# A change to a kernel

A Trainium2 kernel in raw Bass. Each change is traced through the code before it is run; then its result is given, and at the end why.

## The inputs

From the reference program:

~~~python
D_MODEL = 1024
BATCH = 1
SEQ = 256
DEPTH = 2
FOURIER_WIDTH = D_MODEL // 2
FOURIER_GROUPS = 4
CONV_WIDTH = D_MODEL // 2
CONV_KERNEL = 31
HEAD_DIM = 64
N_Q_HEADS = D_MODEL // HEAD_DIM
N_KV_HEADS = N_Q_HEADS // 4
WINDOW = 128
BLOCK = 128
ROPE_THETA = 10000.0
N_EXPERTS = 16
EXPERT_FF = D_MODEL
CAPACITY_FACTOR = 2
EPS = 1e-6
N_EVEN = (DEPTH + 1) // 2
N_ODD = DEPTH // 2
F32 = jnp.float32
DEPTH_2 = 1
GRID_W = 64
CTX_LEN = 256
N_MIX_GROUPS = 4
D_GROUP = D_MODEL // N_MIX_GROUPS
D_MIX = N_MIX_GROUPS * D_GROUP
A_HEADS = 4
A_QK = 32
A_V = D_GROUP // A_HEADS
Q_BLOCK = 128
ROPE_BASE = 10000.0
B_HEADS = 4
B_DIM = D_GROUP // B_HEADS
WIN_R = 8
WIN_C = 16
POOL_SIZES = (2, 4, 8, 16)
POOL_CH = D_GROUP // len(POOL_SIZES)
HY_CH = D_GROUP
HY_ORDER = 2
HY_SHORT = 3
HY_BANDS = 16
HY_EMB = 1 + 2 * HY_BANDS
HY_HIDDEN = 64
HY_SIN_FREQ = 1.0
HY_MIN_DECAY = math.log(1e-2) / 1.5
HY_MAX_DECAY = math.log(1e-2) / 0.3
N_EXPERT_GROUPS = 4
TOPK_GROUPS = 1
TOP_K = 2
def setup_inputs(seed=0):
    out = dict(first_inputs(seed))
    for name, value in second_inputs(seed + 1).items():
        if name != "x":
            out[name + "_2"] = value
    return out
def setup_inputs(seed=0):
    import zlib
    import numpy as np
    out = dict(_drawn_inputs(seed))
    spreads = {}
    factors = {'mix_norm_g': 8.0,
     'ffn_norm_g': 3.786,
     'conv_b': 3.47,
     'conv_ln_g': 8.0,
     'conv_ln_b': 8.0,
     'attn_sink': 8.0,
     'router_b': 8.0,
     'b_rpb_2': 34.04,
     'a_lambda_2': 3.678,
     'pool_scale_2': 2.865}
    for name, (base, spread) in spreads.items():
        noise = np.random.default_rng([zlib.crc32(name.encode()), seed]).standard_normal(out[name].shape)
        drawn = base * np.exp(spread * noise) if base else spread * noise
        out[name] = jnp.asarray(drawn.astype(out[name].dtype))
    for name, factor in factors.items():
        out[name] = (out[name] * factor).astype(out[name].dtype)
    return out
~~~

## The kernel

This version passes the check below. Parts that the changes do not touch are left out, as marked.

~~~python
import numpy as np
import concourse.bass as bass
from concourse import mybir
from concourse.alu_op_type import AluOpType as ALU
from contextlib import ExitStack
# ... lines 6 to 11 stand in the diff
EPS = 1e-6
# ... lines 13 to 18 stand in the diff
    @property
    def sem(self):
        return self.eng.sem
# ... lines 22 to 32 left out
class Eng:
    def __init__(self, sem):
        self.sem, self.items, self.outer, self.last = sem, [], [], None
    def op(self, fn, after=()):
        t = Tok(self)
        after = flat(after)
        for a in after:
            a.used = True
# ... lines 41 to 46 stand in the diff
        self.outer.append(self.items)
        self.items = inner
    def end(self):
        self.items = self.outer.pop()
# ... lines 51 to 53 left out
        for fn, after, t in items:
# ... lines 55 to 62 left out
    def put(self, e, items, seen):
        for fn, after, t in items:
            if after is None:
# ... lines 66 to 68 left out
                with e.Else():
                    if k:
                        e.drain().then_inc(self.sem, k)
                continue
            for a in after:
# ... lines 74 to 80 stand in the diff
        return sum(self.size(t) if after is None else int(t.used) for _, after, t in items)
class Stream:
    def __init__(self, ring, sems):
        self.ring, self.sems = ring, sems
        self.loads, self.main = [], []
        self.zone(0, RING)
    def zone(self, lo, hi):
        self.lo, self.hi, self.at = lo, hi, lo
    def place(self, size):
        if self.at + size > self.hi:
            self.at = self.lo
        off = self.at
# ... lines 93 to 95 left out
    def load(self, src, *dims):
# ... lines 97 to 99 left out
        off, deps = self.place(size)
# ... lines 101 to 109 left out
        l = dict(off=off, size=size, src=src, ap=ap, deps=deps, gone=False, done=[],
                 tok=DTok(self.sems[n % ns], 16 * (n // ns + 1)))
# ... lines 112 to 114 left out
    def scratch(self, size):
        off, deps = self.place(size)
# ... lines 117 to 119 left out
    def side(self, dma):
        self.loads.append(dict(side=dma, gone=True))
    def queue(self, sp):
        for l in self.loads:
# ... lines 124 to 128 left out
            sp.op(lambda e, l=l: e.dma_start(out=l["ap"], in_=l["src"]).then_inc(l["tok"].sem, 16), after)
class Kit:
    def __init__(self, nc, ctx, I, out):
        self.nc, self.I, self.out = nc, I, out
        sem = lambda n: ctx.enter_context(nc.semaphore(n))
        self.newsem = sem
# ... lines 135 to 146 stand in the diff
        self.GATE = self.v(6144, 1024)
        self.ROWS = self.v(7168, 1536)
# ... lines 149 to 162 stand in the diff
            return f.rearrange("p (a b c) -> p a b c", a=dims[0], b=dims[1])
        if len(dims) == 4:
            return f.rearrange("p (a b c d) -> p a b c d", a=dims[0], b=dims[1], c=dims[2])
# ... lines 166 to 171 stand in the diff
            n *= d
        o = self.small_at
        self.small_at += n
        assert self.small_at <= self.A0, self.small_at
        return self.v(o, *dims)
    def bank(self, b, at=0, n=512):
        return self.PS[:, b * 512 + at:b * 512 + at + n]
    def mm(self, out, lhsT, rhs, start, stop, after=()):
        return self.pe.op(lambda e: e.matmul(out, lhsT, rhs, start=start, stop=stop, skip_group_check=True), after)
    def tr(self, out, in_, after=(), n=128):
        return self.pe.op(lambda e: e.transpose(out, in_, self.IDENT[0:n, 0:n]), after)
    def actf(self, out, in_, func, after=(), bias=0.0, scale=1.0, accum=None):
        return self.act.op(lambda e: e.activation(out, in_, func, bias=bias, scale=scale, accum_out=accum), after)
    def copy(self, eng, out, in_, after=()):
        if eng is self.act:
            return self.actf(out, in_, ACTF.Copy, after)
        return eng.op(lambda e: e.tensor_copy(out, in_), after)
    def tt(self, out, in0, in1, op, after=(), eng=None):
        return (eng or self.dve).op(lambda e: e.tensor_tensor(out, in0, in1, op), after)
    def ts(self, out, in0, s1, s2, op0, op1=ALU.bypass, after=(), accum=None, eng=None):
        if s2 is None:
            return (eng or self.dve).op(lambda e: e.tensor_scalar(out, in0, s1, None, op0, accum_out=accum), after)
        return (eng or self.dve).op(lambda e: e.tensor_scalar(out, in0, s1, s2, op0, op1, accum_out=accum), after)
    def stt(self, out, in0, s, in1, op0, op1, after=(), accum=None, eng=None):
        return (eng or self.dve).op(
            lambda e: e.scalar_tensor_tensor(out=out, in0=in0, scalar=s, in1=in1, op0=op0, op1=op1, accum_out=accum), after)
    def red(self, out, in_, op, after=()):
        return self.dve.op(lambda e: e.tensor_reduce(out, in_, AX.X, op), after)
    def dma(self, eng, out, in_, after=(), **kw):
        s = self.newsem(f"s_d{self.nsem}")
        self.nsem += 1
        eng.op(lambda e: e.dma_start(out=out, in_=in_, **kw).then_inc(s, 16), after)
# ... lines 204 to 206 left out
    def side(self, out, in_, after=()):
        s = self.newsem(f"s_d{self.nsem}")
        self.nsem += 1
        t = DTok(s, 16)
        self.dmas.append(t)
        self.w.side(lambda: self.sp.op(lambda e: e.dma_start(out=out, in_=in_).then_inc(s, 16), after))
        return t
def rsqrt(K, out, v, t, tmp=None):
    n = out.shape[1]
    r, a = tmp or (K.small(n), K.small(n))
    t = K.actf(r, v, ACTF.Sqrt, [t])
    t = K.dve.op(lambda e: e.reciprocal(r, r), [t])
    t = K.tt(a, r, r, ALU.mult, [t])
    t = K.tt(a, a, v, ALU.mult, [t])
    t = K.ts(a, a, -0.5, 1.5, ALU.mult, ALU.add, after=[t])
    return K.tt(out, r, a, ALU.mult, [t])
def stats(K, after, junk, X=None):
    X = K.X if X is None else X
    ss, rs = K.small(2), K.small(2)
    t0 = K.actf(junk[:, 0, :], X[:, 0, :], ACTF.Square, after, accum=ss[:, 0:1])
    t1 = K.dve.op(lambda e: e.tensor_tensor_reduce(junk[:, 1, :], X[:, 1, :], X[:, 1, :], 1.0, 0.0,
                                                   ALU.mult, ALU.add, ss[:, 1:2]), after)
    t2 = K.ts(ss, ss, 1.0 / D, EPS, ALU.mult, ALU.add, [t0, t1])
    return rs, rsqrt(K, rs, ss, t2)
def normalise(K, rs, t, free, X=None, out=None):
    X, out = K.X if X is None else X, K.XN if out is None else out
    a = K.actf(out[:, 0, :], X[:, 0, :], ACTF.Copy, [t, free], scale=rs[:, 0:1])
    b = K.ts(out[:, 1, :], X[:, 1, :], rs[:, 1:2], None, ALU.mult, after=[t, free])
    return [a, b]
def turn_xn(K, banks, after, free, XN=None):
    XN = K.XN if XN is None else XN
    out = []
    for c in range(8):
        for i in range(2):
            b = banks[c // 2]
            t = K.tr(K.bank(b, (c % 2) * 256 + i * 128, 128), XN[:, i, c::8], (after + [free]) if c == 0 else [])
        out.append(t)
    return out
def affine_ht(K, banks, turned, A, B, after, HT=None):
    HT = K.HT if HT is None else HT
    out = []
    for c in range(8):
        src = K.bank(banks[c // 2], (c % 2) * 256, 256)
        if (c // 2) % 2 == 0:
            t = K.ts(HT[:, c, :], src, A[:, c:c + 1], B[:, c:c + 1], ALU.mult, ALU.add, [turned[c | 1], after])
        else:
            t = K.actf(HT[:, c, :], src, ACTF.Identity, [turned[c | 1], after], bias=B[:, c:c + 1], scale=A[:, c:c + 1])
        out.append(t)
    return out
def ada_cols(K, rows, q, bank, after, at=0, row=0):
# ... lines 257 to 268 left out
def shift_scale(K, psum, gcol, t):
    A, B = K.small(8), K.small(8)
# ... lines 271 to 276 stand in the diff
               ("cc", 8), ("lng", 4), ("lnb", 4), ("rw0", 128), ("rw1", 128), ("rw2", 128), ("rb0", 16), ("rb1", 16),
               ("rb2", 16), ("sink", 16), ("inv", 32),
# ... lines 279 to 282 left out
def col(K, n):
    o, w = COL[n]
    return K.COLS[:, o:o + w]
def start(K):
    I = K.I
    K.CPAD = K.a(0, 8, 32)
    c = K.side(K.COLS[:, 0:NCOL], I["cols"][:, :])
# ... lines 290 to 296 stand in the diff
               K.side(K.SMALLC[0:1, 1024:1536], I["conv_b"][:, :])]
    K.t_x, K.t_cols = x, c
    z = K.pool.op(lambda e: e.memset(K.ROWS[:, :], 0.0))
    K.z_rows = z
# ... lines 301 to 303 left out
    K.cond = cond
    K.t_cpad = K.copy(K.dve, K.CPAD[:, :, 0], cond[:, 0:8], [s, z2])
    K.t_cond = s
# ... lines 307 to 340 left out
    I = K.I
    K.t_bias00 = ada_bias(K, "adab00", 0, 768, [K.z_rows])
    K.t_bias01 = ada_bias(K, "adab01", 768, 768, [K.z_rows])
    K.l_ada00 = load_ada(K, 0, 0, "ss")
    K.l_c0 = K.w.load(I["cst0"][:, :], 3328)
    w = I["fc_w_in"].rearrange("o (p c) n -> p (o c) n", c=8)
    K.l_fin = [K.w.load(w[:, 2 * i:2 * i + 2, :], 2, 1536) for i in range(4)]
    K.l_ada00g = load_ada(K, 0, 0, "g")
    w = I["fc_w_out"].rearrange("o (c p) n -> p (o c) n", p=128)
    K.l_fout = [K.w.load(w[:, 4 * i:4 * i + 4, :], 4, 1024) for i in range(2)]
    K.l_ada01 = load_ada(K, 0, 1, "all")
def phase0(K):
    I = K.I
# ... lines 354 to 358 left out
    KC, KS = K.a(256, 2, 512), K.a(1280, 2, 512)
    UF, GLU, SIG = K.a(2304, 2, 512), K.a(3328, 2, 512), K.a(4352, 2, 512)
    YC, YS, T = K.a(5376, 2, 512), K.a(6400, 2, 512), K.a(7424, 2, 512)
# ... lines 362 to 367 left out
    rs, t = stats(K, K.t_x, K.XN)
# ... lines 369 to 372 left out
        dst = (KC if k < 2 else KS)[:, k % 2, :]
# ... lines 374 to 377 left out
    turned = turn_xn(K, [2, 3, 4, 5], n + [tk], None)
# ... lines 379 to 382 left out
    tr = K.tt(rows[:, 0:512], K.bank(0), rows[:, 0:512], ALU.add, [ta, adab00])
    ada_cols(K, rows, 0, 1, [tr, tk])
    t = ada_cols(K, rows, 1, 1, [], 8)
    A, B, tab = shift_scale(K, K.bank(1, 0, 16), col(K, "mix0"), t)
    ht = affine_ht(K, [2, 3, 4, 5], turned, A, B, tab)
# ... lines 388 to 439 left out
    tg = ada_g(K, K.l_ada00g, 6, [t_prod_read, K.t_cpad])
    for l in K.l_ada00g:
        l["done"] = [l["last"]]
    tr = K.tt(rows[:, 512:768], K.bank(6, 0, 256), rows[:, 512:768], ALU.add, [tg])
# ... lines 444 to 454 left out
    tg = [K.copy(K.act, K.GATE[:, 512 * h:512 * h + 512], K.bank(2 + h), [t]) for h in range(2)]
# ... lines 456 to 464 left out
        st, mv, sd, rd = K.small(6), K.small(2), K.small(1), K.small(1)
# ... lines 466 to 478 left out
    xs = []
# ... lines 480 to 487 left out
    K.p0_free = cn + yc
# ... lines 489 to 501 left out
    t1 = K.tt(rows[:, 512:768], K.bank(banks[1], 0, 256), rows[:, 512:768], ALU.add)
    ada_cols(K, rows, 0, col_bank, [t0, t1])
    t = ada_cols(K, rows, 1, col_bank, [], 8)
    A, B, tab = shift_scale(K, K.bank(col_bank, 0, 16), gcol, t)
# ... lines 506 to 509 left out
def bc(ap, shape, axis):
    return ap.unsqueeze(axis).to_broadcast(list(shape))
# ... lines 512 to 523 left out
def choose(K, logits, t, rb):
    LG, AFF = K.a(6400, 2, 16), K.a(6432, 2, 16)
    mx, sm, rc = K.small(2), K.small(2), K.small(2)
    AT, WK, EQ, CE, SEL = [K.a(6656 + 256 * k, 256)[0:16, :] for k in range(5)]
# ... lines 528 to 530 left out
    t1 = K.dve.op(lambda e: e.memset(one, 1.0))
# ... lines 532 to 539 left out
        tp = K.tr(K.bank(1, 128 * i, 128)[0:16, :], AFF[:, i, :], [t])
    t = K.copy(K.dve, AT, K.bank(1, 0, 256)[0:16, :], [tp])
    src = AT
# ... lines 543 to 559 left out
    I = K.I
# ... lines 561 to 570 left out
def moe1(K, l, E, xs, ada, hooks):
    loads, rows, bias, pre = ada
    gcol = col(K, f"ffn{l}")
    rs, t = stats(K, xs, K.XN)
    n = normalise(K, rs, t, [])
    A, B, tab, t1 = modulate(K, loads, rows, bias, (0, 1), 1, gcol, pre)
    K.ada_last = t1
    tg, row_read = gate_of(K, rows, t1, (2, 3), xs)
    K.free[["adab11", "adab2b"][l]].append(row_read)
    turned = turn_xn(K, [4, 5, 6, 7], n + xs, None)
    ht = affine_ht(K, [4, 5, 6, 7], turned, A, B, tab)
    rw = col(K, f"rw{l}").rearrange("p (c e) -> p c e", c=8)
# ... lines 583 to 586 left out
    AFF, PV, t = choose(K, lg, t, col(K, f"rb{l}"))
    OH, OHG = K.a(4352, 2, 512), K.a(5376, 2, 512)
    for i in range(2):
        tp = K.pe.op(lambda e, i=i: e.transpose(K.bank(1, 256 + 16 * i, 16), PV[:, 128 * i:128 * i + 128], K.IDENT[0:16, 0:16]), [t])
    iota = bc(K.IOTA[:, 0:32], (128, 16, 32), 1)
    oh = []
# ... lines 593 to 599 left out
    XGT = K.a(256, 8, 512)
    def gather(g, banks, after):
        tt = []
        for c in range(8):
            for i in range(2):
                t = K.mm(K.bank(banks[c // 4], 128 * (c % 4), 128), K.XN[:, i, c::8], OH[:, i, 128 * g:128 * g + 128],
                         i == 0, i == 1, after if c == 0 and i == 0 else [])
            tt.append(t)
        o = []
        for c in range(8):
            dst, src = XGT[:, c, 128 * g:128 * g + 128], K.bank(banks[c // 4], 128 * (c % 4), 128)
            if c < 4:
                o.append(K.ts(dst, src, A[:, c:c + 1], B[:, c:c + 1], ALU.mult, ALU.add, [tt[c | 3]]))
            else:
                o.append(K.actf(dst, src, ACTF.Identity, [tt[c | 3]], bias=B[:, c:c + 1], scale=A[:, c:c + 1]))
        return [o[3], o[7]]
    SG, HID, HT2, YS = K.a(6400, 256), K.a(6656, 256), K.a(6912, 512), K.a(7424, 2, 512)
    g0 = gather(0, (4, 5), [oh[0], oh[1]] + ht)
    st = dict(gu=g0, hid=None, d=[None, None], m=None, s=None)
    xg = {0: g0}
    def up(e):
        w = E[e]
        lhs = lambda c: XGT[:, c, 32 * e:32 * e + 32]
        for k, n in enumerate("gu"):
            for c in range(8):
                ld = w[n][c // 4]
                for j in range(4):
                    t = K.mm(K.bank(4, 256 * k, 256)[32 * j:32 * j + 32, :], lhs(c), ld["ap"][:, c % 4, 256 * j:256 * j + 256],
                             c == 0, c == 7, ([ld["tok"]] if j == 0 else []) + (st["gu"] + xg[e // 4] if k == 0 and c == 0 and j == 0 else []))
                ld["done"] = [t]
        a = K.actf(SG, K.bank(4, 0, 256), ACTF.Silu, [t, st["hid"]])
        b = K.tt(HID, SG, K.bank(4, 256, 256), ALU.mult, [a, st["m"]])
        st["gu"], st["hid"] = [b], b
        return b
# ... lines 634 to 643 left out
        ys = []
# ... lines 645 to 662 left out
    more = []
# ... lines 664 to 673 left out
    xs = []
# ... lines 675 to 678 left out
    K.moe_free = [st["gu"], st["d"], st["m"], t]
# ... lines 680 to 682 left out
def reduced(K, out, x, t, tmp, after=()):
# ... lines 684 to 694 left out
    R = K.ROPE.rearrange("p (k i) (h d) -> p k i h d", k=2, h=2)
# ... lines 696 to 703 left out
    K.t_rope = [a, b, K.dve.last]
def loads_p1(K):
    I = K.I
    K.l_mask = K.w.load(I["mask1"][:, :], 512)
    w = I["attn_w_qkv"].rearrange("o (p c) n -> p (o c) n", c=8)
    K.l_qkv = [K.w.load(w[:, 2 * i:2 * i + 2, :], 2, 1536) for i in range(4)]
    w = I["attn_w_out"].rearrange("o (c p) n -> p (o c) n", p=128)
    K.l_wo = [K.w.load(w[:, 4 * i:4 * i + 4, :], 4, 1024) for i in range(2)]
    K.t_bias11 = ada_bias(K, "adab11", 768, 768, K.free["adab11"])
    K.l_ada11 = load_ada(K, 1, 1, "all")
def phase1(K, xs, mod):
    A, B, tab, t1 = mod
    rs, t = stats(K, xs, K.XN)
    n = normalise(K, rs, t, [])
    tg, row_read = gate_of(K, K.ROWS[:, 0:768], t1, (2, 3), [K.moe_free, xs])
    K.free["adab2a"].append(row_read)
    turned = turn_xn(K, [4, 5, 6, 7], n + [K.moe_free], None)
    ht = affine_ht(K, [4, 5, 6, 7], turned, A, B, tab)
# ... lines 722 to 724 left out
    QT, KT = K.a(1792, 8, 256), K.a(3840, 4, 256)
# ... lines 726 to 728 left out
    OT = K.HT
# ... lines 730 to 739 left out
    last = [None, None]
# ... lines 741 to 751 left out
        last[0] = r
# ... lines 753 to 771 left out
    for b in range(4):
        bank = [6, 7, 0, 1][b]
        for g in range(2):
            for i in range(2):
                j = 2 * b + g
                t = K.tr(K.bank(bank, 256 * g + 128 * i, 128), QR[:, i, 128 * j:128 * j + 128],
                         [qr[b // 2, 0], qr[b // 2, 1]] + ([ktc[b]] if b < 2 else vv))
        qtc.append(K.copy(K.act, QT[:, 2 * b:2 * b + 2, :].rearrange("p a b -> p (a b)"), K.bank(bank), [t]))
# ... lines 780 to 785 stand in the diff
        g, i = units[u]
# ... lines 787 to 793 left out
    def softmax(u):
# ... lines 795 to 801 stand in the diff
                h, j = 4 * g + 2 * k + par, 2 * par + k
                t = K.dve.op(lambda e, j=j, h=h, k=k, par=par: e.tensor_tensor_reduce(
                    p[:, j, :], K.bank(b + par, 256 * k, 256), mask[:, i, :], 0.125, sink[:, h:h + 1], ALU.add, ALU.max, m[:, j:j + 1]),
                    [S[u], turned_p.get(u - 2), K.l_mask["tok"], qr[1, 1]])
# ... lines 806 to 832 left out
        ot[u] = t
# ... lines 834 to 856 left out
    K.p1_free = [oc[7], soft[7], turned_p[7], ot[7]]
    return out
def next_mixer(K, free):
    K.mod1 = modulate(K, K.l_ada10, K.ROWS[:, 0:768], K.t_bias10, (4, 5), 4, col(K, "mix1"), free)
    return [K.mod1[2], K.mod1[3]]
def load_filters(K):
    K.l_filt = K.w.load(K.I["filt"][:, :], 3592)
def filters(K, free):
# ... lines 865 to 869 left out
    w1, w2, b1, b2 = f[0:33, 3456:3520], f[0:64, 3520:3584], f[0:64, 3584:3585], f[0:64, 3585:3586]
    H = K.HT[:, :, :].rearrange("p c n -> p (c n)").rearrange("p (i o d n) -> p i o d n", i=2, o=2, d=2)
    Hf = K.HT[:, :, :].rearrange("p c n -> p (c n)").rearrange("p (i n) -> p i n", i=2)
    XF = K.v(2048, 2048)
    arg, r, tmp = XF[0:64, 0:256], XF[0:64, 256:512], XF[0:64, 512:768]
    h1, h2 = XF[0:64, 768:1024], XF[0:65, 1024:1280]
# ... lines 876 to 895 left out
    R, ra, rb = K.a(8448, 512), K.a(8960, 512), K.a(4352, 512)
# ... lines 897 to 911 left out
    K.KH = XF.rearrange("p (k m n) -> p k m n", k=2, m=2)
# ... lines 913 to 919 left out
    K.t_kh = v
    return [v, t]
def load_ctx(K):
    I = K.I
    K.t_bias2a = K.side(K.ROWS[0:128:32, 0:512], I["adab2"][:, 0:512], [K.free["adab2a"]])
    K.t_bias2b = K.side(K.ROWS[1:128:32, 0:512], I["adab2"][:, 0:512], [K.free["adab2a"]])
    w = I["ada_w_2"].rearrange("o (p c) n -> p (o c) n", c=8)
    K.l_ada2a = [K.w.load(w[:, 2 * i:2 * i + 2, 0:2048], 2, 2048) for i in range(4)]
    K.l_ctx = K.w.load(I["ctx"].rearrange("(i p) n -> p i n", p=128), 2, 1024)
    K.hct = K.w.scratch(2048)
def context(K, free):
# ... lines 931 to 940 left out
    K.A2, K.B2, tab = shift_scale(K, K.bank(5, 0, 16), n1, tc)
    Ac, Bc, tabc = shift_scale(K, K.bank(5, 16, 16), n1, tc)
    K.t_ab2 = tab
    C = K.l_ctx["ap"]
    rs, u = stats(K, [K.l_ctx["tok"], K.t_kh], K.v(4096, 2, 1024), C)
    n = normalise(K, rs, u, [], C, C)
    turned = turn_xn(K, [4, 5, 6, 7], [n, tab, tabc, t], None, C)
    K.l_ctx["done"] = [turned[7]]
    K.HC = K.hct["ap"].rearrange("p (c n) -> p c n", c=8)
# ... lines 950 to 991 left out
def phase2(K, xs):
# ... lines 993 to 1000 left out
    QT = [K.a(5376, 2, 256), K.a(5888, 2, 256)]
    U = K.a(6400, 6, 258)
    VT, YC, YS, T = K.a(6400, 2, 256), K.a(6912, 2, 256), K.a(7424, 2, 256), K.a(7936, 2, 256)
# ... lines 1004 to 1069 left out
    def spectrum(o, src, b0, b1, after):
# ... lines 1071 to 1077 left out
        C, Q = [K.bank(b).rearrange("p (m n) -> p m n", m=2) for b in (b0, b1)]
# ... lines 1079 to 1134 left out
    ps = col(K, "pscale")
# ... lines 1136 to 1138 left out
    junk = K.small(32)
    t1 = K.dve.op(lambda e: e.tensor_tensor_reduce(junk, lamc[:, 0:32], lamc[:, 32:64], 1.0, 0.0, ALU.mult, ALU.add, l1))
    t2 = K.dve.op(lambda e: e.tensor_tensor_reduce(junk, lamc[:, 64:96], lamc[:, 96:128], 1.0, 0.0, ALU.mult, ALU.add, l2), [t1])
    t1 = K.actf(l1, l1, ACTF.Exp, [t1])
    t2 = K.actf(l2, l2, ACTF.Exp, [t2])
    t1 = K.tt(lam, l2, l1, ALU.subtract, [t1, t2])
    tl = K.ts(lam, lam, 0.8 - 0.6, None, ALU.subtract, after=[t1])
    P = [K.a(2304, 2, 512), K.a(3328, 2, 512)]
    AT = [K.a(6400, 4, 128), K.a(6912, 4, 128)]
# ... lines 1148 to 1153 stand in the diff
    ready = [[ra, va], [qb, kb, vb]]
    def score(u):
# ... lines 1156 to 1167 left out
        sc[u] = t
    def softmax(u):
# ... lines 1170 to 1176 stand in the diff
            t = K.ts(mx, mx, -SCA, None, ALU.mult, after=[t])
            for c in range(2):
                e = K.actf(p[:, c, :], K.bank(b + c), ACTF.Exp, [t, tt_.get(u - 2), bk], bias=mx[:, c:c + 1], scale=SCA, accum=sm[:, c:c + 1])
# ... lines 1180 to 1210 left out
    for u in range(16):
# ... lines 1212 to 1217 left out
        if u == 7:
            oa = after_a(K, ov[7], T, YS)
        if u >= 8:
            tm = modulate2(K, u - 8, (3, 5), [sfree[0], sfree[1]])
    K.l_bias["done"] = [soft[15]]
# ... lines 1223 to 1228 stand in the diff
        for j in range(2):
            for a in range(2):
                t = K.tr(K.bank(6 + k, 256 * j + 128 * a, 128), src[:, a, 128 * j:128 * j + 128], [dn, at[14], at[15]])
        mx.append(K.copy(K.act, AB[:, 2 * k:2 * k + 2, :], K.bank(6 + k).rearrange("p (j n) -> p j n", j=2), [t, y]))
# ... lines 1233 to 1250 left out
def after_a(K, t, SQ, AL):
    ss, r, g8 = K.small(8), K.small(8), K.small(64)
# ... lines 1253 to 1270 left out
def modulation2(K, banks, col_bank, t):
    rows = K.ROWS[:, 512:1536]
    t0 = K.tt(rows[:, 0:512], K.bank(banks[0]), rows[:, 0:512], ALU.add, [t, K.t_bias2])
    t1 = K.tt(rows[:, 512:1024], K.bank(banks[1]), rows[:, 512:1024], ALU.add)
    ada_cols(K, rows, 1, col_bank, [t0, t1])
    t = ada_cols(K, rows, 2, col_bank, [], 8)
    A, B, tab = shift_scale(K, K.bank(col_bank, 0, 16), col(K, "n2"), t)
    return A, B, tab, [t0, t1]
def gate_row(K, rows, q, t1, banks, after):
    t = ada_row(K, rows, q, banks, [t1, after])
    return [K.copy(K.act, K.GATE[:, 512 * h:512 * h + 512], K.bank(banks[h]), [t, after]) for h in range(2)], t
BIG = 1e30
def first_max(K, out, v, t, mx, cand, w):
    n = v.shape[2]
    t = K.red(mx, v, ALU.max, [t])
    t = K.tt(cand, v, bc(mx, (128, 2, n), 2), ALU.is_equal, [t])
# ... lines 1287 to 1294 stand in the diff
        for x in d:
# ... lines 1296 to 1309 stand in the diff
    sc = K.tt(SC, SC, bc(rc, (128, 2, 16), 2), ALU.mult, [t])
    t = K.tt(SEL, SC, bc(col(K, "rb2"), (128, 2, 16), 1), ALU.add, [sc])
    v = SEL.rearrange("p i (g n) -> p (i g) n", n=4)
# ... lines 1313 to 1315 left out
    c = K.tt(pr[:, :, 5:6], v[:, :, 0:1], v[:, :, 3:4], ALU.add)
    t = K.red(gs.rearrange("p i g -> p (i g)"), pr, ALU.max, [a, b, c])
# ... lines 1318 to 1327 stand in the diff
    t = K.mm(K.bank(1, 16, 16), tri, CH[:, 1, :], False, True)
    p = K.tt(PV, K.bank(1, 0, 32).rearrange("p (i n) -> p i n", i=2), CH, ALU.mult, [t])
    K.mm(K.bank(1, 64, 16), ones, CH[:, 0, :], True, False, [p])
# ... lines 1331 to 1337 left out
    WI = K.small(4).bitcast(I32)
    wi = K.copy(K.dve, WI[:, 0:3], word[:, 0:3], [t2])
    g = K.tt(G, SC, CH, ALU.mult, [ch, sc])
    g = K.red(sm, G, ALU.add, [g])
# ... lines 1342 to 1348 stand in the diff
    for e in range(16):
        d = {}
# ... lines 1351 to 1355 left out
        out.append(d)
    K.l_fg = K.w.load(I["final_g_2"][:, :], 1024)
# ... lines 1358 to 1389 stand in the diff
        if j:
            w = [K.ts(IOJ, iota[:, 0:64], 64.0 * j, None, ALU.add, after=[st["oh"][b], st["oh"][1 - b]])]
            io = IOJ
        for i in range(2):
# ... lines 1394 to 1501 stand in the diff
            xx = K.X[:, i, 512 * h:512 * h + 512]
            fin.append(K.stt(xx, xx, rs[:, i:i + 1], K.bank(4 + h), ALU.mult, ALU.mult, [t, tf]))
    return fin
def build(nc, I, out):
    with ExitStack() as ctx:
# ... lines 1507 to 1526 left out
        xs = phase0(K)
        hooks = {14: lambda free: next_mixer(K, free)}
        xs = moe1(K, 0, E0, xs, (K.l_ada01, K.ROWS[:, 768:1536], K.t_bias01, K.p0_free), hooks)
        xs = phase1(K, xs, K.mod1)
        hooks = {1: lambda free: filters(K, free), 13: lambda free: context(K, free), 14: lambda free: context_kv(K, free)}
        xs = moe1(K, 1, E1, xs, (K.l_ada11, K.ROWS[:, 768:1536], K.t_bias11, K.p1_free), hooks)
        xs, mod2 = phase2(K, xs)
        xs = moe2(K, E2, xs, mod2)
        finish(K, ctx, xs)
def finish(K, ctx, xs):
# ... lines 1537 to 1545 left out
    def _(e):
        K.pe.emit(e)
    @blk.scalar
    def _(e):
        K.act.emit(e)
    @blk.vector
    def _(e):
        K.dve.emit(e)
    @blk.gpsimd
    def _(e):
        K.pool.emit(e)
    @blk.sync
    def _(e):
# ... lines 1559 to 1565 left out
def constants():
# ... lines 1567 to 1577 left out
    cst0 = np.concatenate([two(fwd), two(csss), two(inv), cc], axis=1)
    lag = 15 - np.arange(31)
# ... lines 1580 to 1589 stand in the diff
    ang = ang.astype(np.float64).T
    cosT, sinT = [np.tile(np.concatenate([g, g], axis=0), (4, 1)) for g in (np.cos(ang), np.sin(ang))]
    perm = np.zeros((128, 128))
# ... lines 1593 to 1615 left out
def lay(x):
    a = dict(constants())
    cols = dict(mix0=x["mix_norm_g"][0], mix1=x["mix_norm_g"][1], ffn0=x["ffn_norm_g"][0], ffn1=x["ffn_norm_g"][1],
# ... lines 1619 to 1679 left out
~~~

## The check

Each version is built for the chip and then run in the instruction-level simulator with its race detector on. The run must end, and the outputs must be finite and agree with the reference within bounds. A version can fail by a data race, a semaphore race, a deadlock, NaN or inf, wrong values, a read of memory that it has not written, or a refusal by the build. The simulator fills memory that was never written with NaN and refuses most reads of bytes that still belong to an earlier tile. The race detector takes semaphore waits and drains, with what follows from them, as order. Queue order serves between TensorE's matmuls and transposes, except in the row-tile case below; on another engine it does not order a compute instruction's write after an earlier compute instruction's read, whatever the distance. It also counts as data races, when nothing orders them, two engines on one PSUM bank and 32-partition quadrant, reads included; two matmuls from different row tiles of one tiling mode into one bank and quadrant; and two Pool instructions in which different Q7 cores both read or both write the same 16 partitions, the cores being counted from each operand's start partition. A wait on an engine's compute instruction covers its earlier compute instructions. Most reads of SBUF or PSUM bytes last written under another tensor's name are refused, padding included.

## Change 1, to the kernel above

~~~diff
--- before.py
+++ after.py
@@ -6,6 +6,7 @@
 import math
 F32 = mybir.dt.float32
 I32 = mybir.dt.int32
+F32R = mybir.dt.float32r
 ACTF = mybir.ActivationFunctionType
 AX = mybir.AxisListType
 D = 1024
@@ -13,6 +14,7 @@
 RING = 32768
 PI = math.pi
 MAGIC = 12582912.0
+MASK = -4096
 class Tok:
     def __init__(self, eng):
         self.eng, self.used, self.value = eng, False, None
@@ -41,6 +43,8 @@
         self.items.append((fn, after, t))
         self.last = t
         return t
+    def wait(self, after):
+        self.op(None, after)
     def begin(self, cond):
         inner = []
         self.items.append((cond, None, inner))
@@ -74,7 +78,7 @@
                 if seen.get(a.sem.num, 0) < a.value:
                     e.wait_ge(a.sem, a.value)
                     seen[a.sem.num] = a.value
-            ins = fn(e)
+            ins = fn and fn(e)
             if t.used:
                 ins.then_inc(self.sem, 1)
     def size(self, items):
@@ -135,12 +139,15 @@
         self.pe, self.act, self.dve = Eng(sem("s_pe")), Eng(sem("s_act")), Eng(sem("s_dve"))
         self.pool, self.sp = Eng(sem("s_pool")), Eng(sem("s_sp"))
         self.ring = ctx.enter_context(nc.sbuf_tensor("ring", [128, RING], F32))
+        with nc.sbuf_tensor("rounded", [128, 20432], F32R) as self.FR:
+            pass
         self.AR = ctx.enter_context(nc.sbuf_tensor("arena", [128, 20432], F32))
         self.PS = ctx.enter_context(nc.psum_tensor("psum", [128, 4096], F32))
         self.w = Stream(self.ring, [sem(f"s_w{i}") for i in range(20)])
         self.nsem, self.dmas = 0, []
         self.free = dict(adab10=[], adab11=[], adab2a=[], adab2b=[])
-        self.small_at = 9824
+        self.FOUR = self.v(9930, 16)
+        self.small_at = 9946
         self.X = self.v(0, 2, 1024)
         self.XN = self.v(2048, 2, 1024)
         self.HT = self.v(4096, 8, 256)
@@ -149,14 +156,15 @@
         self.IDENT = self.v(8704, 128)
         self.RONE = self.v(8832, 128)
         self.IOTA = self.v(8960, 64)
-        self.COLS = self.v(9024, 800)
+        self.COLS = self.v(9024, 778)
+        self.ONES = self.v(9802, 128)
         self.ROPE = self.a(9472, 4, 64)
     A0 = 10496
-    def v(self, off, *dims):
+    def v(self, off, *dims, at=None):
         n = 1
         for d in dims:
             n *= d
-        f = self.AR[:, off:off + n]
+        f = (at or self.AR)[:, off:off + n]
         if len(dims) == 2:
             return f.rearrange("p (a b) -> p a b", a=dims[0])
         if len(dims) == 3:
@@ -166,6 +174,8 @@
         return f
     def a(self, off, *dims):
         return self.v(self.A0 + off, *dims)
+    def one_pass(self, off, *dims):
+        return self.v(off, *dims, at=self.FR)
     def small(self, *dims):
         n = 1
         for d in dims:
@@ -271,6 +281,46 @@
     a = K.stt(A, psum[:, 8:16], 1.0, gcol, ALU.add, ALU.mult, [t])
     b = K.copy(K.dve, B, psum[:, 0:8], [t])
     return A, B, [a, b]
+def router_columns(K, l, A, B, tab, RW, bank, after):
+    rw = col(K, f"rw{l}").rearrange("p (c e) -> p c e", c=8)
+    R = RW.rearrange("p (c e) -> p c e", c=8)
+    sh, sm, lbr = K.a(9728, 128), K.a(9856, 16), K.small(16)
+    z = K.pool.op(lambda e: e.memset(RW, 0.0), after)
+    t = K.tt(sh.rearrange("p (c e) -> p c e", c=8), rw, bc(B, (128, 8, 16), 2), ALU.mult, [tab, K.t_cols, after])
+    u = K.tt(R[:, :, 0:16], rw, bc(A, (128, 8, 16), 2), ALU.mult, [z])
+    t = K.red(sm, sh.rearrange("p (c e) -> p e c", c=8), ALU.add, [t])
+    t = K.mm(K.bank(bank, 0, 16), K.ONES, sm, True, True, [t, K.t_const, after])
+    t = K.tt(lbr, K.bank(bank, 0, 16), col(K, f"rb{l}"), ALU.add, [t]) if l < 2 else K.copy(K.dve, lbr, K.bank(bank, 0, 16), [t])
+    return R, lbr, [t, u]
+def columns_of_x(K, xs, banks, free):
+    x = [xs[0:2], xs[2:4]]
+    d, ss, rs = K.small(1), K.small(2), K.small(2)
+    K.actf(d, K.IDENT[:, 0:1], ACTF.Sqrt, [K.t_const])
+    junk = K.XN
+    q = [K.actf(junk[:, i, :], K.X[:, i, :], ACTF.Square, [x[i], free], accum=ss[:, i:i + 1]) for i in range(2)]
+    turned = []
+    for i in range(2):
+        for c in range(8):
+            b = banks[c // 2]
+            t = K.tr(K.bank(b, (c % 2) * 256 + i * 128, 128), K.X[:, i, c::8], [x[i], free] if c == 0 else [])
+            turned.append(t)
+    tc = []
+    for k in range(4):
+        dst = K.HT[:, 2 * k:2 * k + 2, :].rearrange("p c n -> p (c n)")
+        tc.append(K.copy(K.act if k == 3 else K.dve, dst, K.bank(banks[k]), [turned[9 + 2 * k], free]))
+    t = K.ts(ss, ss, 1.0 / D, EPS, ALU.mult, ALU.add, q)
+    return K.HT, tc, rs, rsqrt(K, rs, ss, t)
+def logits(K, LG, LT, cols, tc, rwa, lbr, rs, after, banks):
+    b0, b1 = banks
+    for c in range(8):
+        j = c % 4
+        t = K.mm(K.bank(b0, 0, 256)[32 * j:32 * j + 32, :], rwa[:, c, :], cols[:, c, :], c < 4, c >= 4, [tc[c // 2], after])
+    t = K.copy(K.dve, LT, K.bank(b0, 0, 256), [t])
+    for i in range(2):
+        u = K.mm(K.bank(b1, 16 * i, 16), LT[:, 128 * i:128 * i + 128], K.FOUR, True, True, [t])
+    for i in range(2):
+        t = K.stt(LG[:, i, :], K.bank(b1, 16 * i, 16), rs[:, i:i + 1], lbr, ALU.mult, ALU.add, [u, after])
+    return t
 COL = {}
 _at = 0
 for _n, _w in [("mix0", 8), ("mix1", 8), ("ffn0", 8), ("ffn1", 8), ("n1", 8), ("n2", 8), ("c", 8), ("c2", 8),
@@ -290,7 +340,7 @@
     x = [K.side(K.X[:, i, :], I["x"][128 * i:128 * i + 128, :]) for i in range(2)]
     K.POS = K.small(2).bitcast(I32)
     K.t_pos = K.side(K.POS, I["pos"][:, :])
-    K.t_const = K.side(K.v(8704, 320), I["const"][:, :])
+    K.t_const = [K.side(K.v(8704, 320), I["const"][:, 0:320]), K.side(K.v(9802, 144), I["const"][:, 320:464])]
     K.SMALLC = K.a(7424, 1536)
     K.l_t31 = [K.side(K.SMALLC[0:31, 0:512], I["t31"][:, :]),
                K.side(K.SMALLC[0:31, 512:1024], I["conv_w"][0, :, :]),
@@ -780,6 +830,7 @@
     sink = col(K, "sink")
     mask = K.l_mask["ap"].rearrange("p (i k) -> p i k", i=2)
     units = [(g, i) for g in range(4) for i in range(2)]
+    tiny = [[K.small(4) for _ in range(5)] for _ in range(2)]
     S, soft, turned_p, ptc, ot, oc = {}, {}, {}, {}, {}, {}
     s_free = {0: [qr[0, 0], qr[0, 1]], 1: [qr[1, 0], qr[1, 1]]}
     def score(u):
@@ -795,7 +846,7 @@
         g, i = units[u]
         b = 2 + 2 * (u % 2)
         p = P[u % 2]
-        m, nm, sm, ex, rd = K.small(4), K.small(4), K.small(4), K.small(4), K.small(4)
+        m, nm, sm, ex, rd = tiny[u % 2]
         mm_ = []
         for par in range(2):
             for k in range(2):
@@ -1148,6 +1199,7 @@
     SCA = 32.0 ** -0.5
     bias = K.l_bias["ap"].rearrange("p (i h n) -> p i h n", i=2, h=4)
     RB = K.small(8)
+    tiny = [[K.small(2) for _ in range(3)] for _ in range(2)]
     units = [(0, h, i) for h in range(4) for i in range(2)] + [(1, h, i) for h in range(4) for i in range(2)]
     sc, soft, tt_, at, ov = {}, {}, {}, {}, {}
     sfree = {0: [rope_done, pu, z, hz, va, bk, kb, ht], 1: [vb, pl, rt, va]}
@@ -1170,7 +1222,7 @@
         kind, h, i = units[u]
         b = 2 + 2 * (u % 2)
         p = P[u % 2]
-        mx, sm, rd = K.small(2), K.small(2), K.small(2)
+        mx, sm, rd = tiny[u % 2]
         if kind == 0:
             for c in range(2):
                 t = K.red(mx[:, c:c + 1], K.bank(b + c), ALU.max, [sc[u]])
@@ -1223,6 +1275,7 @@
     OB = T.rearrange("p a (h d) -> p (a h) d", d=64)
     ob = K.tt(OB, K.bank(1).rearrange("p (a n) -> p a n", a=8), bc(RB, (128, 8, 64), 2), ALU.mult, [ov[15], K.t_rb, oa])
     mod = modulation2(K, (3, 5), 2, tm)
+    K.router2 = router_columns(K, 2, mod[0], mod[1], mod[2], K.a(9472, 256), 2, mod[2])
     g1, gr = gate_row(K, K.ROWS, 2, mod[3], (4, 3), [mod[3], sfree[0], sfree[1], rt, pl, rope_done])
     mx = []
     for k, (src, dn) in enumerate(((YS, oa), (T, ob))):
@@ -1287,8 +1340,8 @@
     t = K.tt(cand, cand, w, ALU.mult, [t])
     t = K.red(mx, cand, ALU.max, [t])
     return K.tt(out, cand, bc(mx, (128, 2, n), 2), ALU.is_equal, [t])
-def route2(K, logits, t):
-    o = 5376
+def route2(K, LG, t, G, PV):
+    o = 4096
     def tile(*d):
         nonlocal o
         n = 1
@@ -1296,14 +1349,14 @@
             n *= x
         o += n
         return K.a(o - n, *d)
-    SC, SEL, ONE, CH, CAND, G, PV = [tile(2, 16) for _ in range(7)]
+    SC, SEL, CH, CAND, TOP = [tile(2, 16) for _ in range(4)] + [tile(2, 8)]
     e1, e2, e3 = tile(2, 16), tile(2, 16), tile(2, 16).bitcast(I32)
     prs = tile(2, 4, 6)
     gs, gm, gc = tile(2, 4), tile(2, 4), tile(2, 4)
     mx, sm, rc = K.small(2), K.small(2), K.small(2)
-    w16, w4 = bc(K.l_tri["ap"][:, 256:272], (128, 2, 16), 1), bc(K.l_tri["ap"][:, 268:272], (128, 2, 4), 1)
-    t = K.red(mx, logits, ALU.max, [t, K.l_tri["tok"]])
-    t = K.tt(SC, logits, bc(mx, (128, 2, 16), 2), ALU.subtract, [t])
+    w4 = bc(K.l_tri["ap"][:, 268:272], (128, 2, 4), 1)
+    t = K.red(mx, LG, ALU.max, [t, K.l_tri["tok"]])
+    t = K.tt(SC, LG, bc(mx, (128, 2, 16), 2), ALU.subtract, [t])
     t = fine_exp(K, SC, t, [e1, e2, e3])
     t = K.red(sm, SC, ALU.add, [t])
     t = K.dve.op(lambda e: e.reciprocal(rc, sm), [t])
@@ -1318,10 +1371,12 @@
     t = first_max(K, gm, gs, t, mx, gc, w4)
     t = K.ts(gm, gm, 1.0, BIG, ALU.subtract, ALU.mult, after=[t])
     t = K.tt(v, v, bc(gm.rearrange("p i g -> p (i g)"), (128, 8, 4), 2), ALU.add, [t])
-    t1 = first_max(K, CH, SEL, t, mx, CAND, w16)
-    t = K.stt(SEL.rearrange("p i n -> p (i n)"), CH.rearrange("p i n -> p (i n)"), -2.0 * BIG, SEL.rearrange("p i n -> p (i n)"), ALU.mult, ALU.add, [t1])
-    t = first_max(K, ONE, SEL, t, mx, CAND, w16)
-    ch = K.tt(CH, CH, ONE, ALU.add, [t])
+    for i in range(2):
+        u = K.dve.op(lambda e, i=i: e.max(TOP[:, i, :], SEL[:, i, :]), [t])
+    u = K.dve.op(lambda e: e.memset(TOP[:, :, 2:8], 2 * BIG), [u])
+    for i in range(2):
+        t = K.dve.op(lambda e, i=i: e.match_replace(CAND[:, i, :], TOP[:, i, :], SEL[:, i, :], -4 * BIG), [u])
+    ch = K.ts(CH, CAND, -4 * BIG, None, ALU.is_equal, after=[t])
     tri, ones = K.l_tri["ap"][:, 0:128], K.l_tri["ap"][:, 128:256]
     K.mm(K.bank(1, 0, 16), tri, CH[:, 0, :], True, True, [ch, K.l_tri["tok"]])
     K.mm(K.bank(1, 16, 16), ones, CH[:, 0, :], True, False)
@@ -1342,7 +1397,7 @@
     g = K.dve.op(lambda e: e.reciprocal(rc, sm), [g])
     g = K.tt(G, G, bc(rc, (128, 2, 16), 2), ALU.mult, [g])
     K.l_tri["done"] = [t, t2]
-    return G, PV, WI, p, g, wi
+    return WI, p, g, wi
 def load_experts2(K):
     I = K.I
     out = []
@@ -1358,32 +1413,30 @@
     return out
 def moe2(K, E, xs, mod):
     A, B, tab, t1 = mod
-    rs, t = stats(K, xs, K.XN)
-    n = normalise(K, rs, t, [])
-    tg, row_read = gate_row(K, K.ROWS, 5, t1, (2, 3), [xs, K.p2_free])
-    turned = turn_xn(K, [4, 5, 6, 7], [n, K.p2_free], None)
-    ht = affine_ht(K, [4, 5, 6, 7], turned, A, B, [tab, K.p2_free])
-    rw = col(K, "rw2").rearrange("p (c e) -> p c e", c=8)
-    for i in range(2):
-        for c in range(8):
-            t = K.mm(K.bank(0, 16 * i, 16), K.HT[:, c, 128 * i:128 * i + 128], rw[:, c, :], c == 0, c == 7, [ht[c], xs])
-    G, PV, WI, tp, tgt, twi = route2(K, K.bank(0, 0, 32).rearrange("p (i e) -> p i e", i=2), t)
+    rwa, lbr, trw = K.router2
+    cols, tc, rs, t = columns_of_x(K, xs, [2, 3, 4, 5], K.p2_free)
+    XN = K.a(7168, 2, 1024)
+    n = [K.actf(XN[:, i, :], K.X[:, i, :], ACTF.Copy, [t, K.p2_free], scale=rs[:, i:i + 1]) for i in range(2)]
+    LG, G, PV = K.a(4064, 2, 16), K.a(9792, 2, 16), K.a(9824, 2, 16)
+    tl = logits(K, LG, K.a(9216, 256), cols, tc, rwa, lbr, rs, [trw, t], (0, 1))
+    tg, row_read = gate_row(K, K.ROWS, 5, t1, (2, 3), [xs, K.p2_free, tc])
+    WI, tp, tgt, twi = route2(K, LG, tl, G, PV)
     regs = {}
     def take(q, name):
         def f(e):
             regs[name] = [e.value_load(WI[0:1, k:k + 1], min_val=0, max_val=65535) for k in range(3)]
         q.op(f, [twi])
     engines = {"pe": K.pe, "act": K.act, "dve": K.dve}
-    for nm, q in engines.items():
-        take(q, nm)
     iota = K.IOTA
     X2T = [K.a(256, 8, 128), K.a(1280, 8, 128)]
     OH = [K.a(2304, 2, 2, 64), K.a(2560, 2, 2, 64)]
-    OHG = [K.a(2816, 2, 64), K.a(2944, 2, 64)]
-    SG, HID, HT2, YS = K.a(3072, 256), K.a(3328, 256), K.a(3584, 512), K.a(4096, 2, 512)
-    IOJ = K.a(5120, 64)
-    st = dict(x=[[], []], xr=[[], []], oh=[[], []], ohr=[[], []], og=[], ogr=[], gu=[ht, turned[7], tg], hid=[], hr=[], b7=[ht, turned[7]],
-              h2=[], h2r=[], d=[[ht, turned[7]], [ht, turned[7]]], ys=[[], []], s=[tg, tp, twi, tgt])
+    SG, HID, H2 = K.a(2816, 256), K.a(3072, 256), K.a(3328, 256)
+    OT = [K.a(3584, 256), K.a(3840, 256)]
+    Y = K.a(4096, 2, 512)
+    OTM, H2M, YM, IOJ = K.a(9216, 256), K.a(9472, 256), K.a(5120, 2, 512), K.a(9728, 64)
+    GP = [K.small(1), K.small(1), K.small(1)]
+    st = dict(x=[[], []], xr=[[], []], oh=[[], []], ohr=[[], []], b4=[tc], hid=[], hr=[], tr=[tc], sp=[tc],
+              split=[], ot=[[], []], otr=[[], []], h2=[], h2r=[], b=[[tc], [tc]], y=[[], []], yr=[[], []], s=[tg, tl, tp, twi, tgt])
     def onehot(b, e, ne, j):
         io = iota[:, 0:64]
         w = []
@@ -1394,108 +1447,135 @@
             t = K.tt(OH[b][:, i, 0:ne, :], bc(PV[:, i, e:e + ne], (128, ne, 64), 2), bc(io, (128, ne, 64), 1), ALU.is_equal,
                      [tp, w, st["ohr"][b]])
         st["oh"][b] = [t]
-    def gather(b, ne, half):
-        n = 64 * ne
+    def gather(b, ne, half, eng):
+        w = 64 * ne
         cs = range(4 * half, 4 * half + 4) if ne == 2 else range(8)
         for k, c in enumerate(cs):
             for i in range(2):
-                t = K.mm(K.bank(7, n * k, n), K.XN[:, i, c::8], OH[b][:, i, 0:ne, :].rearrange("p a s -> p (a s)"), i == 0, i == 1,
-                         [st["oh"][b], st["b7"], n0])
+                o = OH[b][:, i, 0:ne, :].rearrange("p a s -> p (a s)")
+                t = K.mm(K.bank(5 + half, w * k, w), XN[:, i, c::8], o, i == 0, i == 1, [st["oh"][b], st["b"][half], n])
         st["ohr"][b] = [t, st["ohr"][b]]
         out = []
         for k, c in enumerate(cs):
-            dst, src = X2T[b][:, c, 0:n], K.bank(7, n * k, n)
-            out.append(K.ts(dst, src, A[:, c:c + 1], B[:, c:c + 1], ALU.mult, ALU.add, [t, st["xr"][b]]))
-        st["b7"] = [out[-1]]
-        st["x"][b] = [st["x"][b], out[-1]]
-    n0 = n
+            dst, src = X2T[b][:, c, 0:w], K.bank(5 + half, w * k, w)
+            if eng is K.act:
+                out.append(K.actf(dst, src, ACTF.Identity, [t, st["xr"][b]], bias=B[:, c:c + 1], scale=A[:, c:c + 1]))
+            else:
+                out.append(K.ts(dst, src, A[:, c:c + 1], B[:, c:c + 1], ALU.mult, ALU.add, [t, st["xr"][b]]))
+        st["b"][half] = out[-2:]
+        st["x"][b] = [st["x"][b], out[-2:]]
     def up(e, b, s):
         w = E[e]
         for k, nme in enumerate("gu"):
             for c in range(8):
                 for j in range(2):
                     t = K.mm(K.bank(4, 256 * k, 256)[64 * j:64 * j + 64, :], X2T[b][:, c, 64 * s:64 * s + 64],
-                             w[nme]["ap"][:, c, 256 * j:256 * j + 256], c == 0, c == 7, [w[nme]["tok"], st["gu"], st["x"][b]] if j == 0 else [])
+                             w[nme]["ap"][:, c, 256 * j:256 * j + 256], c == 0, c == 7, [w[nme]["tok"], st["b4"], st["x"][b]] if j == 0 else [])
         st["xr"][b] = [t]
         a = K.actf(SG, K.bank(4, 0, 256), ACTF.Silu, [t, st["hid"]])
         h = K.tt(HID, SG, K.bank(4, 256, 256), ALU.mult, [a, st["hr"]])
-        st["gu"], st["hid"] = [h], [h]
-        return t
-    def spread(e, b, s):
-        for i in range(2):
-            t = K.ts(OHG[0][:, i, :], OH[b][:, i, s, :], G[:, i, e:e + 1], None, ALU.mult, after=[st["oh"][b], tgt, st["ogr"]])
+        st["hid"] = [h]
+    def spread(e, b, s, ot, p):
         for i in range(2):
             for j in range(2):
-                u = K.mm(K.bank(7, 256 + 128 * i, 128)[64 * j:64 * j + 64, :], OHG[0][:, i, :], K.IDENT, True, True, [t, st["b7"]])
-        st["ogr"], st["ohr"][b] = [u], [t, st["ohr"][b]]
-    def down(e):
+                t = K.mm(K.bank(7, 256 + 128 * i, 128)[64 * j:64 * j + 64, :], OH[b][:, i, s, :], K.IDENT, True, True,
+                         [st["oh"][b], st["tr"], st["sp"]])
+        st["sp"] = st["ot"][p] = [K.copy(K.act, ot, K.bank(7, 256, 256), [t, st["otr"][p]])]
+    def down(e, b, s, h2, gp, order, between=None):
         w = E[e]["d"]
         for k in range(2):
-            t = K.tr(K.bank(7, 128 * k, 128), HID[:, 128 * k:128 * k + 128], [st["hid"], st["b7"]])
+            t = K.tr(K.bank(7, 128 * k, 128), HID[:, 128 * k:128 * k + 128], [st["hid"], st["sp"], st["tr"]])
         st["hr"] = [t]
-        m = K.copy(K.act, HT2, K.bank(7), [t, st["h2r"]])
-        st["b7"] = [m]
-        for h in range(2):
+        st["tr"] = m = [K.copy(K.act, h2, K.bank(7, 0, 256), [t, st["h2r"]])]
+        for i in range(2):
+            for j in range(2):
+                t = K.mm(K.bank(4, 0, 1)[64 * j:64 * j + 64, :], OH[b][:, i, s, :], G[:, i, e:e + 1], i == 0, i == 1, [tgt, st["hid"]])
+        st["ohr"][b] = [t, st["ohr"][b]]
+        st["b4"] = g = [K.copy(K.act, gp, K.bank(4, 0, 1), [t, st["y"]])]
+        if between:
+            between()
+        ps = []
+        for h in order:
             for k in range(2):
                 for i in range(2):
-                    t = K.mm(K.bank(5 + h)[64 * i:64 * i + 64, :], HT2[:, 128 * k + 64 * i:128 * k + 64 * i + 64],
-                             w["ap"][:, 2 * i + k, 512 * h:512 * h + 512], k == 0, k == 1, [w["tok"], m, st["d"][h]])
-            y = K.tt(YS[:, h, :], K.bank(5 + h), K.GATE[:, 512 * h:512 * h + 512], ALU.mult, [t, st["ys"][h], tg])
-            st["d"][h] = [y]
-        return t
-    def add(first, last):
-        for h in range(2):
+                    t = K.mm(K.bank(5 + h)[64 * i:64 * i + 64, :], h2[:, 128 * k + 64 * i:128 * k + 64 * i + 64],
+                             w["ap"][:, 2 * i + k, 512 * h:512 * h + 512], k == 0, k == 1, [w["tok"], m, st["b"][h]])
+            ps.append(t)
+        st["h2r"] = [t]
+        return ps, g
+    def gated(h, t, out, gp, after):
+        y = K.stt(out[:, h, :], K.bank(5 + h), gp, K.GATE[:, 512 * h:512 * h + 512], ALU.mult, ALU.mult, [t, tg, after])
+        st["b"][h] = [y]
+        return y
+    def main(e, b, s, between):
+        p = e % 2
+        up(e, b, s)
+        spread(e, b, s, OT[p], p)
+        if e > 1:
+            add(e - 1)
+        order = (1 - p, p)
+        ps, g = down(e, b, s, H2, GP[p], order, between)
+        for h, t in zip(order, ps):
+            y = gated(h, t, Y, GP[p], [g, st["yr"][h]])
+            st["y"][h] = [y]
+    def add(e):
+        p = e % 2
+        for h in (1 - p, p):
             for i in range(2):
-                t = K.mm(K.bank(2 * i + h), HT2[:, 256 + 128 * i:256 + 128 * i + 128], YS[:, h, :], first, last, [st["d"][h], st["s"]])
-            st["ys"][h] = [t]
-        st["h2r"] = [t]
-        st["s"] = [t]
+                t = K.mm(K.bank(2 * i + h), OT[p][:, 128 * i:128 * i + 128], Y[:, h, :],
+                         e == 0, e == 15, [st["y"][h], st["ot"][p], st["s"]])
+            st["yr"][h] = [t]
+        st["otr"][p] = [t]
         return t
     def more(e, j):
+        outer = {k: list(v) for k, v in st.items()}
         for nm, q in engines.items():
             q.begin(lambda eng, nm=nm: ((regs[nm][j - 1] >> e) & 1) > 0)
         b = (e // 2) % 2
         onehot(b, e, 1, j)
-        gather(b, 1, 0)
+        gather(b, 1, 0, K.dve)
         up(e, b, 0)
-        spread(e, b, 0)
-        t = down(e)
-        t = add(False, False)
+        spread(e, b, 0, OTM, 2)
+        ps, g = down(e, b, 0, H2M, GP[2], (1, 0))
+        for h, t in zip((1, 0), ps):
+            y = gated(h, t, YM, GP[2], g)
+            for i in range(2):
+                t = K.mm(K.bank(2 * i + h), OTM[:, 128 * i:128 * i + 128], YM[:, h, :], False, False, [y, st["ot"][2], st["s"]])
+        ends = [t, y, K.act.last]
+        for q in engines.values():
+            q.wait(ends)
         if j < 3:
-            t = more(e, j + 1)
+            more(e, j + 1)
         for nm, q in engines.items():
             q.end()
-        return t
+        st.update(outer)
+    st["ot"].append([]), st["otr"].append([])
     onehot(0, 0, 2, 0)
-    gather(0, 2, 0)
-    gather(0, 2, 1)
+    gather(0, 2, 0, K.dve)
+    gather(0, 2, 1, K.act)
+    for nm, q in engines.items():
+        take(q, nm)
     for e in range(16):
         b = (e // 2) % 2
-        up(e, b, e % 2)
-        spread(e, b, e % 2)
-        if e % 2 == 1 and e < 15:
-            pass
-        down(e)
-        add(e == 0, e == 15)
-        if e % 2 == 1:
-            t = more(e - 1, 1)
-            t = more(e, 1)
-            for k in (e - 1, e):
-                for nme in "gud":
-                    E[k][nme]["done"] = [t]
-            if e < 15:
-                onehot(1 - b, e + 1, 2, 0)
-                gather(1 - b, 2, 0)
-                gather(1 - b, 2, 1)
+        if e % 2 == 0 and e < 14:
+            onehot(1 - b, e + 2, 2, 0)
+        main(e, b, e % 2, (lambda: gather(1 - b, 2, e % 2, K.act)) if e < 14 else None)
+        if e == 0:
+            add(0)
+        more(e, 1)
+        t = K.pe.op(lambda eng: eng.drain())
+        for nme in "gud":
+            E[e][nme]["done"] = [t]
+    t = add(15)
     out = []
     for i in range(2):
         for h in range(2):
             xx = K.X[:, i, 512 * h:512 * h + 512]
             out.append(K.tt(xx, xx, K.bank(2 * i + h), ALU.add, [t]))
     for h in range(2):
-        tf = K.mm(K.bank(4 + h), K.RONE[0:1, :], K.l_fg["ap"][0:1, 512 * h:512 * h + 512], True, True, [K.l_fg["tok"], st["gu"], st["d"]])
+        tf = K.mm(K.bank(4 + h), K.RONE[0:1, :], K.l_fg["ap"][0:1, 512 * h:512 * h + 512], True, True, [K.l_fg["tok"], st["b4"], st["b"]])
     K.l_fg["done"] = [tf]
-    rs, t = stats(K, out, K.XN)
+    rs, t = stats(K, out, XN)
     fin = []
     for i in range(2):
         for h in range(2):
@@ -1580,10 +1660,13 @@
     t31 = np.concatenate([np.cos(np.outer(lag, w)), np.sin(np.outer(lag, w))], axis=1) / 256
     k, q = np.meshgrid(np.arange(256), np.arange(128))
     m1 = [np.where(np.abs(k - (q + 128 * i)) <= 128, 0.0, -1e30) for i in range(2)]
-    const = np.zeros((128, 320), np.float32)
+    const = np.zeros((128, 464), np.float32)
     const[:, 0:128] = np.eye(128)
     const[0::32, 128:256] = 1
     const[:, 256:320] = np.arange(1, 65)
+    const[:, 320:448] = 1
+    for j in range(4):
+        const[32 * j:32 * j + 16, 448:464] = np.eye(16)
     z, decay = filter_grid()
     iv = (10000.0 ** (-np.arange(8) / 8)).astype(np.float32)
     ang = np.concatenate([np.outer((t // 64).astype(np.float32), iv), np.outer((t % 64).astype(np.float32), iv)], axis=1)
~~~

### Trace

1. Hunks in order.
- `F32R`, `MASK`: new constants.
- `Eng.wait` and `fn and fn(e)`: items that only wait.
- `Kit`: tensor "rounded" (`FR`, [128, 20432], closed at once) ahead of "arena"; `FOUR` 9930..9946, `small_at` 9946, `COLS` 778 wide, `ONES` 9802..9930; `v(at=)`, `one_pass`.
- New `router_columns`, `columns_of_x`, `logits`.
- `t_const`: two DMAs, the second into 9802..9946.
- `phase1`, `phase2`: softmax scalars in two reused sets `tiny`.
- `phase2`: `router_columns` into `K.a(9472, 256)`, bank 2.
- `route2`: tiles from 4096; `max`, `memset`, `match_replace` pick the top two.
- `moe2`: new prologue; gather in banks 5 and 6; gate column in bank 4; spread in bank 7; deferred `add`; `more` per expert; PE drain.
- `constants`: `const` 464 wide.

2. Does "rounded" double the space? Its block closes before "arena" opens, so ring 131072 B plus arena 81728 B stays 212800 B per partition; with 16384 B of scratch that is 229184 B, under 229376 B. `one_pass` has no caller in the printed lines, so no byte is written under the second name.

3. Constants. 9024+778 = 9802, +128 = 9930, +16 = 9946; the DMA moves 144 columns, 320:464, matching ones and the four `eye(16)` blocks. `NCOL` is left out. The small area shrinks from 672 to 550 words; `tiny` saves 8×20−40 = 120 and at least 8×6−12 = 36; prologue and `GP` add about 20. Net need falls by at least 136 against a loss of 122, so the assert holds with any prior total up to 672.

4. `tiny` reuse. Unit u rewrites set u%2. In `phase1` the writer of `m` waits on `turned_p.get(u - 2)`, in `phase2` the exp waits on `tt_.get(u - 2)` and the reduce on `sc[u]`. The readers of `ex`, `rd`, `sm` in unit u−2 are left out.

5. `router_columns`. Pool memsets `RW` (a 9472..9728) after `tab`; `ROPE` sits there. `tab` is made of DVE tokens later than the rope reads of `phase1`, which are DVE instructions too, so the rope reads are covered. The DVE write of `R` waits on `z`, which follows `tab`. The bank 2 matmul waits on a DVE token later than `tab`, the last reads of that bank by `shift_scale`. `sh`, `sm` form a waited chain.

6. `columns_of_x`, `logits`. Transposes fill banks 2..5; copy k waits on `turned[9 + 2 * k]`, that is i=1, c=2k+1, the last write of bank k: 9, 11, 13, 15. `logits` writes bank 0 quadrant j=c%4, start at c<4, accumulate at c≥4; the Trainium skill, PSUM — Partial Sum Buffer, limits the clearing to the quadrants written, so the four groups stand apart. Whether `xs` covers the old readers of banks 0 and 1 is in omitted lines. `FOUR` sums the quadrants, rows 16..31 being zero from the memset. The logit is rs·Σx·A·w + ΣB·w, as before.

7. `route2`. Tiles take 128+16+96+48+24+52 = 364 words, 4096..4460, under `Y`. The first write of `Y` waits on `g`, behind the gate matmul waiting on `tgt`, the last DVE token of `route2`. `TOP[:, :, 2:8]` becomes 2e30, matching nothing; two values are replaced and `CH` marks them. `LT` shares 9216 with `OTM`, `RW` shares 9472 with `H2M`; both old readers are PE matmuls earlier than the tokens those ACT copies wait on.

8. Bank 4, e=0. `up` waits on `b4=[tc]`; Silu reads columns 0:256, the DVE multiply waits on it; the gate matmul waits on `hid`; the ACT copy to `gp` follows; `up(1)` waits on that copy. The copy also waits on `st["y"]`, the last reader of `GP[p]`. One engine at a time.

9. Bank 7. `spread(0)` writes 256:512, ACT copies to `OT[0]`; the transposes wait on `sp`; `spread(1)` waits on `tr` and `sp`. `OT[p]` rewrites wait on `otr[p]`: e=2 on `add(0)`, e=3 on `add(1)`, issued in `main(2)`. `H2` waits on `h2r`.

10. Banks 5 and 6. e=0: gather half 0 uses bank 5 after `b[0]`, ACT evacuates, order (1,0) sends the down matmuls to bank 6 first, then bank 5 after those ACT tokens. e=1 mirrors it. `up(2)` waits on `x[1]`, both halves. `X2T[1-b]` writes wait on `xr`. `add` runs for 0, then 1..14 inside `main(2..15)`, then 15; only `add(0)` starts. `Y` half h is rewritten after `yr[h]`, set by `add(e - 1)` earlier in the same `main`.

11. `more(e, 1)` now runs after every expert. Its first act is `onehot(b, e, 1, j)`, writing `OH[b][:, i, 0:1, :]`, then `gather(b, 1, 0)`, writing `X2T[b][:, c, 0:64]`: slot 0. For even e, expert e+1 uses slot 1, columns 64:128, untouched. For odd e both slots are spent; the next pair lives in 1−b. `spread` and the gate read slot 0 inside. Consistent. The nested `more(e, j + 1)` follows the all-engine wait on `ends`.

12. `st.update(outer)` restores tokens; the copy `list(v)` is shallow, but entries are replaced, not mutated. Does outer work race with the branch? Each engine waits inside on `ends`: last PE matmul, last `gated`, last ACT copy. A wait covers earlier instructions, so later writes to bank 4, 5, 7, `SG`, `HID` are ordered. No outer wait names an inner token except through the drain; the skipped path supplies the counts by `e.drain().then_inc(self.sem, k)`. `wait` tokens are never marked used, so `ins` None is not touched.

13. Entry into the branch. Inner gather waits on `b[0]`; at e=0 that is `gated`'s `y`. `up` waits on `b4`, `x[b]`; `IOJ` on both `oh`. `IOJ` (9728) overlays `sh`, whose reader `red` was waited on by the matmul behind `lbr`, known to DVE. `GP[2]`, `YM`, `OTM`, `H2M` across branches are covered by `ends`. The accumulation into banks 0..3 follows `add(0)` in PE order; `more(15)` precedes `add(15)`, which adds on.

14. Did the removed `st["s"] = [t]` or `turn_xn` carry waits? `s` was PE to PE. Banks 6 and 7 start with `[tc]`; `tc` follows `free` and `xs`. Bank 4 and 5 copies are in `tc`. `gate_row` waits on `tc` for banks 2, 3; `add(0)` waits on `tg`, `tl`, `tp`, `twi`.

15. `K.pe.op(lambda eng: eng.drain())` carries the increment; the same PSUM page names a drain as a valid completion signal. The final `stats` junk `XN` is written after `out`, behind `add(15)`, later than every gather. The `tf` matmuls wait on `b4` and `b`.

16. No fault is shown by printed lines. Open points are the `tiny` readers of step 4 and the small-area total. The riskiest new access is the outer reuse of banks 5 and 7 after a taken branch, closed by `q.wait(ends)`. The version is expected to pass.

Verdict before the run: it passes the check (chance of passing: 60 in 100).

### Result

The version passed the check.

## Why change 1 passed

A near version read memory that it had not written, or went out of bounds:

~~~text
RuntimeError: Attempt to read data for sbuf tensor arena (id: 8) accessed memory that's potentially conflicting with
  - rounded (line 142, 
~~~

From that version to this one (the hunks that bear on the fault; 3 others are left out):

~~~diff
--- before.py
+++ after.py
@@ -1432,10 +1431,8 @@
     X2T = [K.a(256, 8, 128), K.a(1280, 8, 128)]
     OH = [K.a(2304, 2, 2, 64), K.a(2560, 2, 2, 64)]
-    OHR = [K.one_pass(K.A0 + 2304, 2, 2, 64), K.one_pass(K.A0 + 2560, 2, 2, 64)]
     SG, HID, H2 = K.a(2816, 256), K.a(3072, 256), K.a(3328, 256)
-    OT = [K.one_pass(K.A0 + 3584, 256), K.one_pass(K.A0 + 3840, 256)]
-    Y, YH, YL = K.a(4096, 2, 512), K.one_pass(K.A0 + 5120, 2, 512), K.one_pass(K.A0 + 6144, 2, 512)
-    YU = K.a(8192, 2, 512)
-    OTM, H2M, YM, IOJ = K.a(9216, 256), K.a(9472, 256), K.a(7168, 2, 512), K.a(9728, 64)
+    OT = [K.a(3584, 256), K.a(3840, 256)]
+    Y = K.a(4096, 2, 512)
+    OTM, H2M, YM, IOJ = K.a(9216, 256), K.a(9472, 256), K.a(5120, 2, 512), K.a(9728, 64)
     GP = [K.small(1), K.small(1), K.small(1)]
     st = dict(x=[[], []], xr=[[], []], oh=[[], []], ohr=[[], []], b4=[tc], hid=[], hr=[], tr=[tc], sp=[tc],
@@ -1448,5 +1445,5 @@
             io = IOJ
         for i in range(2):
-            t = K.tt(OHR[b][:, i, 0:ne, :], bc(PV[:, i, e:e + ne], (128, ne, 64), 2), bc(io, (128, ne, 64), 1), ALU.is_equal,
+            t = K.tt(OH[b][:, i, 0:ne, :], bc(PV[:, i, e:e + ne], (128, ne, 64), 2), bc(io, (128, ne, 64), 1), ALU.is_equal,
                      [tp, w, st["ohr"][b]])
         st["oh"][b] = [t]
@@ -1456,12 +1453,6 @@
         for k, c in enumerate(cs):
             for i in range(2):
-                if st["split"]:
-                    o = OHR[b][:, i, 0:ne, :].rearrange("p a s -> p (a s)")
-                    for p, X in enumerate((XH, XL)):
-                        t = K.mm(K.bank(5 + half, w * k, w), X[:, i, c::8], o, i == 0 and p == 0, i == 1 and p == 1,
-                                 [st["oh"][b], st["b"][half], st["split"]])
-                else:
-                    o = OH[b][:, i, 0:ne, :].rearrange("p a s -> p (a s)")
-                    t = K.mm(K.bank(5 + half, w * k, w), XN[:, i, c::8], o, i == 0, i == 1, [st["oh"][b], st["b"][half], n])
+                o = OH[b][:, i, 0:ne, :].rearrange("p a s -> p (a s)")
+                t = K.mm(K.bank(5 + half, w * k, w), XN[:, i, c::8], o, i == 0, i == 1, [st["oh"][b], st["b"][half], n])
         st["ohr"][b] = [t, st["ohr"][b]]
         out = []
~~~

The rule comes from the check and the message: most reads of bytes last written under another tensor's name are refused. This change creates the second name: `with nc.sbuf_tensor("rounded", [128, 20432], F32R) as self.FR: pass` is freed just before "arena" is allocated, and the message names these two as conflicting. It holds because nothing calls `one_pass`, so every access to those bytes goes through `AR`.

The deciding line is in `onehot`: `K.tt(OH[b][:, i, 0:ne, :], ...)`. The near version wrote `OHR[b]`, taken as `K.one_pass(K.A0 + 2304, 2, 2, 64)`, the same offset as `OH[0] = K.a(2304, 2, 2, 64)`, words 12800..13056. The first `gather(0, 2, 0, K.dve)` takes the `else` branch if `st["split"]` is still empty (it starts as `[]`; the line that fills it is not printed) and reads `OH[b]`: an arena read of bytes written as "rounded". The message gives no instruction, so this pair is likely the first, not proven; `spread` and the gate matmul read `OH[b][:, i, s, :]` the same way.

The alias was deliberate and that read waits on `st["oh"][b]`, so the refusal concerns names, not order. Whether a float32r write leaves the bits that a float32 read expects was not run on a chip. The pass settles nothing there either.

The trace in hindsight. The forecast was right. Step 2 decided it: `one_pass` has no printed caller; 212800 B recounts. Step 7's count holds: 128+16+96+48+24+52 = 364 words, 4096..4460. Two steps misname a token without changing the outcome. Step 8 calls `st["y"]` the last reader of `GP[p]`, but it holds the `gated` tokens of expert e−1, which read `GP[1-p]`; they come later on DVE, so the wait still covers the readers of `GP[p]`. Step 10 places `add(e - 1)` in the same `main`, but for e=1 `yr[h]` comes from `add(0)`, issued after `main(0)`. Steps 3, 4 and 6 rested on left-out lines (`NCOL`, the prior small total, the `tiny` readers, `xs`), as did step 5's cover for the rope reads and step 12's skipped-path count. The pass settles these in the simulator: the assert held and no race was reported. The last step ranked `q.wait(ends)` riskiest; the near version failed on the alias instead.

To carry over. When a change lays a second tensor name over the same SBUF bytes, list every view taken under it and check that each read uses the name that last wrote those bytes, in every branch of the Python code, the first trip included.
